# A change to a kernel

A Trainium2 kernel in raw Bass. Each change is traced through the code before it is run; then its result is given, and at the end why.

## The inputs

From the reference program:

~~~python
D_MODEL = 1024
BATCH = 1
SEQ = 256
DEPTH = 2
GRID_W = 64
CTX_LEN = 256
LN_EPS = 1e-5
HEAD_DIM = 64
N_HEADS_A = D_MODEL // (2 * HEAD_DIM)
V_DIM = 2 * HEAD_DIM
QK_W = N_HEADS_A * 2 * HEAD_DIM
V_W = N_HEADS_A * V_DIM
ATTN_OUT = V_W
ATTN_SCALE = HEAD_DIM ** -0.5
Q_BLOCK = 128
ROPE_BASE = 10000.0
ROPE_AXIS_PAIRS = HEAD_DIM // 4
CHUNK = 128
SGU_GROUPS = 4
SGU_W = D_MODEL // 2
SGU_GC = SGU_W // SGU_GROUPS
AB_IN = 2 * QK_W + V_W + 2 * SGU_W
AB_OUT = ATTN_OUT + SGU_W
AB_SPLITS = [QK_W, 2 * QK_W, 2 * QK_W + V_W, 2 * QK_W + V_W + SGU_W]
POOL_WINDOWS = (2, 4, 8, 16)
N_POOL_GROUPS = len(POOL_WINDOWS)
POOL_W = D_MODEL
POOL_GC = POOL_W // N_POOL_GROUPS
P_HEADS = 8
N_KEYS = 128
N_EXPERTS = N_KEYS * N_KEYS
P_TOPK = 16
D_KEY = 256
D_KEY_HALF = D_KEY // 2
PEER_BLOCK = 128
N_MIXERS = 2
N_MOBA = (DEPTH + 1) // 2
N_GDN = DEPTH // 2
MOBA_HEAD_DIM = 128
MOBA_HEADS = D_MODEL // MOBA_HEAD_DIM
MOBA_WIDTH = MOBA_HEADS * MOBA_HEAD_DIM
MOBA_BLOCK = 256
def setup_inputs(seed=0):
    out = dict(first_inputs(seed))
    for name, value in second_inputs(seed + 1).items():
        if name != "x":
            out[name + "_2"] = value
    return out
def setup_inputs(seed=0):
    import zlib
    import numpy as np
    out = dict(_drawn_inputs(seed))
    spreads = {}
    factors = {'ada_b': 2.736,
     'diff_lam': 5.426,
     'diff_norm_g': 7.489,
     'sgu_ln_g': 8.0,
     'sgu_ln_b': 29.767,
     'sgu_b': 7.094,
     'pool_scale': 4.979,
     'ln_g_2': 11.692,
     'ln_b_2': 12.06,
     'gdn_norm_w_2': 49.764}
    for name, (base, spread) in spreads.items():
        noise = np.random.default_rng([zlib.crc32(name.encode()), seed]).standard_normal(out[name].shape)
        drawn = base * np.exp(spread * noise) if base else spread * noise
        out[name] = __import__('jax').numpy.asarray(drawn.astype(out[name].dtype))
    for name, factor in factors.items():
        out[name] = (out[name] * factor).astype(out[name].dtype)
    return out
~~~

## The kernel

This version passes the check below. Parts that the changes do not touch are left out, as marked.

~~~python
import math
import numpy as np
import concourse.bass as bass
from concourse import mybir
F = mybir.dt.float32
U32 = mybir.dt.uint32
ALU = mybir.AluOpType
ACT = mybir.ActivationFunctionType
AX = mybir.AxisListType.X
NEG = -1e30
ALPHA = 4.0 ** 0.25
F16 = mybir.dt.float16
R = mybir.dt.float32r
# ... lines 14 to 19 left out
LEAD = 22
CONST_AT = {}
def constants():
# ... lines 23 to 53 left out
    put("pool", pool.transpose(1, 0, 2, 3).reshape(128, 2048))
    i, j = p[:, None], p[None, :]
    put("causal", np.where(j <= i, 0.0, NEG))
    put("utri", (i <= j) * 1.0)
    put("mD", np.where(j > i, -NEG, 0.0))
    put("mDT", np.where(j < i, NEG, 0.0))
# ... lines 60 to 62 left out
            put("m1", m * 1.0)
        put(f"mt{b}", m.T * 1.0)
# ... lines 65 to 71 stand in the diff
    for name, w in table:
        out[name] = (at, w)
# ... lines 74 to 77 left out
def experts_and(layer, extra):
    out, extra = [(f"up{layer}", n) for n in range(LEAD // 2)], list(extra)
    for n in range(128 - LEAD):
        out.append((f"uv{layer}", n))
        if n % 4 == 3 and extra:
# ... lines 83 to 94 left out
class Signal:
    def __init__(self, sem):
        self.sem, self.n, self.base = sem, 0, 0
    def up(self):
        self.n += 1
        return self.sem
    def at(self, k):
        assert k > 0
        return self.sem, self.base + k
    def now(self):
        return self.sem, self.n
class Signals(dict):
# ... lines 107 to 113 left out
    def of(self, *names):
        return [self[x] for x in names]
# ... lines 116 to 126 left out
def build(nc, w, cst_d, prm_d, rows_d, cnd_d, x_d, xT_d, cT_d, sguw_d, lng_d, out_d):
    pe, dve, act, pool, sp = nc.tensor, nc.vector, nc.scalar, nc.gpsimd, nc.sync
    sg = Signals(nc)
    d, a, g = sg.of("dve_step", "act_step", "pool_step")
    sg.of("ln_loaded", "x_turned", "pe_end", "dve_end", "act_end", "pool_end")
    def sb(name, n, dt=F):
        return nc.alloc_sbuf_tensor(name, [128, n], dt)
    ring = sb("ring", RING * 2048)
    XS = sb("XS", 2048)
    HT = sb("HT", 2048)
    TMP = sb("TMP", 2048)
    GR = sb("GR", 1024)
    LN = sb("LN", 2048)
    CP = sb("CP", CONST_AT["persist_end"][0])
    PR = sb("PR", PRM_N)
    RW = sb("RW", ROW_AT["kept_end"][0])
# ... lines 143 to 148 stand in the diff
    hT = HT[:, :].rearrange("p (c t) -> p c t", c=8)
    lng, lnb = LN[:, 0:1024], LN[:, 1024:2048]
    mod0, modc, mod1 = MOD[:, 0:48], MOD[:, 48:64], MOD[:, 64:112]
    mod2 = [MOD[:, 112:136], MOD[:, 136:160]]
    YB = [[0, 1], [2, 3]]
    def cp(name):
        at, n = CONST_AT[name]
        return CP[:, at:at + n]
    ident, ones, iota, iota16 = cp("ident"), cp("ones"), cp("iota"), cp("iota16")
    def prm(name):
        at, n = PRM_AT[name]
        return PR[:, at:at + n]
    def row(name):
        at, n = ROW_AT[name]
# ... lines 163 to 186 left out
    def read_done(kind, i):
        n = ITEM[kind, i]
        return was_read[n % RING], n // RING + 1
    def sp_ring():
        for n, (kind, i) in enumerate(STREAM):
            s = n % RING
            src = w[kind][i]
            if n >= RING:
                sp.wait_ge(was_read[s], n // RING)
            sp.dma_start(ring[:, s * 2048:s * 2048 + src.shape[1]], src).then_inc(full[s], 16)
    sp_ring()
    meetings = [0]
    def meet():
# ... lines 200 to 206 left out
        for eng in (pe, dve, act, pool):
            for e in ends:
                eng.wait_ge(e.sem, k)
# ... lines 210 to 228 left out
    def transpose4(bank, src, k0=0):
# ... lines 230 to 249 left out
    def dve_ada_end(kind, n, cols, bias, scales):
        dve.wait_ge(*read_done(kind, n))
        dve.tensor_tensor(cols, cols, bias, ALU.add).then_inc(d.up(), 1)
        for s in scales:
            dve.wait_ge(*d.now())
            dve.tensor_scalar(cols[:, s:s + 8], cols[:, s:s + 8], 1.0, None, ALU.add).then_inc(d.up(), 1)
    def dve_gate(cols, work):
        diagonal, = sg.of("gate_diagonal")
        dve.tensor_tensor(work.rearrange("p (c m) -> p c m", c=8), ident.unsqueeze(1).to_broadcast([128, 8, 128]),
                          cols.unsqueeze(2).to_broadcast([128, 8, 128]), ALU.mult).then_inc(diagonal.up(), 1)
    def pe_gate(work, banks):
        diagonal, sums = sg.of("gate_diagonal", "gate_sums")
# ... lines 262 to 264 left out
    def act_gate(banks):
        sums, gate = sg.of("gate_sums", "gate")
        act.wait_ge(*sums.at(1))
# ... lines 268 to 284 stand in the diff
            dve.wait_ge(*sd.at(k))
            dve.reciprocal(rs[:, tb:tb + 1], rs[:, tb:tb + 1]).then_inc(d.up(), 1)
# ... lines 287 to 296 stand in the diff
            dve.tensor_tensor(tmp[:, tb, sl], PS[:, YB[tb][nh], :], GR[:, sl], ALU.mult).then_inc(d.up(), 1)
            dve.wait_ge(*d.now())
            dve.scalar_tensor_tensor(xs[:, tb, sl], xs[:, tb, sl], ALPHA, tmp[:, tb, sl],
                                     ALU.mult, ALU.add).then_inc(d.up(), 1)
            wrote = d.now()
            if late is not None:
                normalize(late, 1)
                late = None
            o = (tb * 2 + nh) * 6
            dve.wait_ge(*wrote)
            dve.bn_stats(st[:, o:o + 6], xs[:, tb, sl]).then_inc(d.up(), 1)
            seen[tb] += 1
            if seen[tb] == 2:
                dve.wait_ge(*d.now())
                dve.bn_aggr(mv[:, 2 * tb:2 * tb + 2], st[:, tb * 12:tb * 12 + 12]).then_inc(d.up(), 1)
                dve.wait_ge(*d.now())
                dve.tensor_scalar(rs[:, tb:tb + 1], mv[:, 2 * tb + 1:2 * tb + 2], 1e-5, None,
# ... lines 314 to 323 stand in the diff
        def root(tb):
            act.wait_ge(*var.at(tb + 1))
            act.sqrt(rs[:, tb:tb + 1], rs[:, tb:tb + 1]).then_inc(sd.up(), 1)
        def scaled(tb):
            act.wait_ge(*nrm.at(tb + 1))
            act.activation(xs[:, tb, :], xs[:, tb, :], ACT.Identity, bias=nm[:, tb:tb + 1],
                           scale=rs[:, tb:tb + 1]).then_inc(scale.up(), 1)
        root(0)
# ... lines 332 to 371 stand in the diff
            dve.tensor_tensor(HL[:, c, :], hT[:, c, :], HH[:, c, :].bitcast(F), ALU.subtract).then_inc(h_lo.up(), 1)
    class Parts:
# ... lines 374 to 376 left out
        def of(self, m):
            s = m % self.n * 2048
            return self.HI[:, s:s + 2048], self.LO[:, s:s + 2048]
    def act_hi(parts, kind, i, m, *slot_free):
        hi, = sg.of("hi")
# ... lines 382 to 384 left out
        act.copy(parts.of(m)[0], slot_of(kind, i)).then_inc(hi.up(), 1)
    def dve_lo(parts, kind, i, m):
        hi, = sg.of("hi")
        h, l = parts.of(m)
        dve.wait_ge(*hi.at(m + 1))
        dve.tensor_tensor(l, slot_of(kind, i), h.bitcast(F), ALU.subtract).then_inc(read_of(kind, i), 1)
    def pool_lo(parts, kind, i, m):
        hi, = sg.of("hi")
        h, l = parts.of(m)
        pool.wait_ge(*hi.at(m + 1))
        pool.tensor_tensor(l, slot_of(kind, i), h.bitcast(F), ALU.subtract).then_inc(read_of(kind, i), 1)
    def pe_rows3(parts, kind, m0, HH, HL, k_first):
        y, = sg.of("y_done")
        group, = sg.of("group")
        for n in range(4):
            hi, lo = parts.of(m0 + n)
            h3, l3 = (z.rearrange("p (c f) -> p c f", c=4) for z in (hi, lo))
            nh, kg = n // 2, n % 2
            pe.wait_ge(*read_done(kind, n))
# ... lines 404 to 435 left out
    def pool_start():
# ... lines 437 to 439 left out
        pool.dma_start(PR[:, :], prm_d).then_inc(fetched["prm"], 16)
# ... lines 441 to 443 left out
        pool.dma_start(hT, xT_d.rearrange("(c p) t -> p c t", p=128)).then_inc(fetched["xT"], 16)
        pool.dma_start(hcT, cT_d.rearrange("(c p) t -> p c t", p=128)).then_inc(fetched["cT"], 16)
        pool_ln(0)
    def act_start():
# ... lines 448 to 453 left out
        act.copy(XH, hT).then_inc(x_hi.up(), 1)
        act.wait_ge(*x_in.at(2))
        act.copy(YH, hcT).then_inc(x_hi.up(), 1)
    def dve_start():
# ... lines 458 to 461 left out
        dve.wait_ge(fetched["prm"], 16)
# ... lines 463 to 475 left out
        dve.tensor_tensor(XL, hT, XH.bitcast(F), ALU.subtract).then_inc(x_lo.up(), 1)
# ... lines 477 to 494 left out
    def pe_ab():
# ... lines 496 to 502 left out
        for n in range(16):
            hi, lo = ab.of(n)
            pe.wait_ge(*read_done("abin", n))
# ... lines 506 to 540 left out
    def dve_ab():
        evac, rot, cos, sin, add = sg.here("evac", "rotated", "rope_cos", "rope_sin", "rope_add")
        def rotate(r):
# ... lines 544 to 546 left out
            if r >= 2:
                dve.wait_ge(*add.at(r - 1))
# ... lines 549 to 552 left out
            dve.tensor_tensor(dst, dst, tm, ALU.add).then_inc(add.up(), 1)
# ... lines 554 to 592 left out
    def dve_sgu():
        lam_sum, lam_exp, var, sd, v, s_done, u = sg.here(
# ... lines 595 to 606 left out
        for tb in range(2):
# ... lines 608 to 611 left out
        dve.tensor_scalar(rs, m2[:, :, 1], 1e-5, None, ALU.add).then_inc(var.up(), 1)
        dve.wait_ge(*sd.at(1))
# ... lines 614 to 616 left out
        for tb in range(2):
# ... lines 618 to 622 left out
            dve.tensor_tensor(gv[:, tb, :], gv[:, tb, :], sgb[:, 512:1024], ALU.add).then_inc(v.up(), 1)
# ... lines 624 to 626 left out
                t = dve.scalar_tensor_tensor(gu[:, tb, sl], PS[:, tb, sl], prm("sgub")[:, g4:g4 + 1],
                                             gu[:, tb, sl], ALU.add, ALU.mult)
            t.then_inc(u.up(), 1)
    def act_sgu():
        lam_sum, lam_exp, var, sd, turned = sg.here("lam_sum", "lam_exp", "sgu_var", "sgu_sd", "sgu_turned")
        act.wait_ge(*lam_sum.at(1))
        act.activation(lam[:, 0:2], lam[:, 0:2], ACT.Exp).then_inc(lam_exp.up(), 1)
        act.wait_ge(*var.at(1))
        act.sqrt(SM[:, 28:30], SM[:, 28:30]).then_inc(sd.up(), 1)
        for tb in range(2):
            act.wait_ge(*turned.at(tb + 1))
            act.copy(catT[:, 8:12, tb * 128:(tb + 1) * 128], PS[:, 2 + tb, :].rearrange("p (g q) -> p g q", g=4))
    def pe_sgu():
        v, s_done, u, turned = sg.here("sgu_v", "sgu_mixed", "sgu_gated", "sgu_turned")
        pe.wait_ge(fetched["sguw"], 16)
        for tb in range(2):
# ... lines 643 to 648 left out
            transpose4(2 + tb, lambda j: gu[:, tb, j * 128:(j + 1) * 128]).then_inc(turned.up(), 1)
# ... lines 650 to 691 left out
    def dve_attention():
        s_, mx, e_, comb, o_, oc = sg.here("scores", "maxima", "exps", "combined", "o_done", "o_kept")
        for step in range(NU + 3):
# ... lines 695 to 706 left out
            if 0 <= u < NU:
# ... lines 708 to 717 left out
                dve.scalar_tensor_tensor(Am, P[:, 0, :], s8[:, 6:7], P[:, 1, :], ALU.mult, ALU.add).then_inc(comb.up(), 1)
# ... lines 719 to 747 left out
    def dve_head_norm():
# ... lines 749 to 754 left out
        dve.tensor_reduce(r, t3, AX, ALU.add).then_inc(d.up(), 1)
        dve.wait_ge(*d.now())
        dve.tensor_scalar(r, r, 1.0 / 128, 1e-5, ALU.mult, ALU.add).then_inc(ms.up(), 1)
# ... lines 758 to 765 left out
    def pe_about():
        normed, tr, kept, y, gate = sg.here("o_normed", "o_turned", "o_in", "y_done", "gate")
# ... lines 768 to 773 left out
        for nh in range(2):
            for kg in range(3):
                pe.wait_ge(*loaded("about", n))
                wt = slot_of("about", n).rearrange("p (c f) -> p c f", c=4)
                for tb in range(2):
                    for c in range(4):
                        kc = kg * 4 + c
                        t = mm(PS[:, YB[tb][nh], :], catT[:, kc, tb * 128:(tb + 1) * 128], wt[:, c, :], kc == 0, kc == 11)
                    if kg == 2 and tb == 0:
                        t.then_inc(y.up(), 1)
                t.then_inc(read_of("about", n), 1)
                n += 1
    def dve_about():
        y, = sg.here("y_done")
        dve_head_norm()
# ... lines 789 to 795 stand in the diff
        act.wait_ge(*ms.at(1))
# ... lines 797 to 801 left out
        act_ln()
# ... lines 803 to 809 stand in the diff
    sg.stage()
    HEADS = 8
    BIG = -3.0e38
# ... lines 813 to 819 stand in the diff
        HH, HL = (ar.get("h_part", 2048, "p (c t) -> p c t", dt=R, c=8) for _ in range(2))
# ... lines 821 to 825 left out
        wq, up_, uv, down_, keys = (f"{x}{layer}" for x in ("wq", "up", "uv", "down", "keys"))
        at = [0]
# ... lines 828 to 839 left out
        order = ([GR[:, 256 * i:256 * i + 256] for i in range(4)] + [LN[:, 256 * i:256 * i + 256] for i in range(8)]
# ... lines 841 to 881 left out
        def pe_up(s):
            if s >= LEAD:
                pe.wait_ge(*u_lo.at(s - LEAD // 2 + 1))
            elif s % 2:
                pe.wait_ge(*read_done(up_, s // 2))
# ... lines 887 to 891 left out
            for c in range(8):
                t = mm3(PS[:, 6 + s % 2, 0:256], (h3[:, c, :], l3[:, c, :]), (HH[:, c, :], HL[:, c, :]), c == 0, c == 7)
            t.then_inc(up_d.up(), 1)
        def act_gelu(s):
# ... lines 896 to 901 stand in the diff
                act_u(j, up_, j // 2, j % 2)
# ... lines 903 to 922 left out
        def pe_route():
            pe.wait_ge(*read_done(keys, 0))
            pe.wait_ge(*h_lo.at(4))
            for h in range(HEADS):
# ... lines 927 to 930 left out
                pe.wait_ge(*read_done(wq, h))
                for b in range(2):
# ... lines 933 to 935 left out
                    projT3(hi_, lo_, b, HH, HL, PS[:, i % 4, 0:256]).then_inc(group.up(), 1)
# ... lines 937 to 948 left out
            for n, src in enumerate((x1, x2, E)):
                if n == 2:
                    pe.wait_ge(*best.at(2))
                for tb in range(2):
                    t = pe.transpose(PS[:, n, tb * 128:(tb + 1) * 128], src[:, tb * 128:(tb + 1) * 128], ident)
# ... lines 954 to 956 left out
        def act_route():
# ... lines 958 to 964 stand in the diff
                if h + 1 < HEADS:
# ... lines 966 to 1008 left out
        def dve_finish(h):
            dve.wait_ge(*eq_m.at(h + 1))
            for s, dst in enumerate((x1, x2)):
                es = eS[h % 2][:, s * 512:(s + 1) * 512].rearrange("p (t k a) -> p t k a", t=2, k=16)
                d3 = dst.rearrange("p (t h k) -> p t h k", t=2, h=8)[:, :, h, :]
                t = dve.tensor_reduce(d3, es, AX, ALU.add)
            if h == HEADS - 1:
                t.then_inc(best.up(), 1)
# ... lines 1017 to 1026 stand in the diff
                eq_ = eS[h % 2]
                dve.wait_ge(*s_in.at(h + 1))
# ... lines 1029 to 1035 left out
                dve.tensor_tensor(c1.rearrange("p (t a b) -> p t a b", t=2, a=16),
                                  t4[:, :, 0, :].unsqueeze(3).to_broadcast([128, 2, 16, 16]),
                                  t4[:, :, 1, :].unsqueeze(2).to_broadcast([128, 2, 16, 16]), ALU.add).then_inc(d.up(), 1)
# ... lines 1039 to 1059 left out
            dve.tensor_reduce(rr, e3, AX, ALU.add).then_inc(d.up(), 1)
# ... lines 1061 to 1064 left out
            dve.wait_ge(*d.now())
            dve.tensor_tensor(e3, e3, rr.unsqueeze(2).to_broadcast([128, 16, 16]), ALU.mult).then_inc(best.up(), 1)
# ... lines 1067 to 1073 stand in the diff
                if h == HEADS - 1:
                    for j in LEAD_AT["before"]:
# ... lines 1076 to 1083 left out
            for j in LEAD_AT["after"]:
# ... lines 1085 to 1103 left out
        def act_rows(q):
# ... lines 1105 to 1109 left out
            act.activation(rows(q), rows(q), ACT.Relu, bias=1.0, scale=-1.0, saturate=False).then_inc(rows_act.up(), 1)
# ... lines 1111 to 1193 left out
        def pe_down(s):
# ... lines 1195 to 1197 left out
            if s < N0:
                pe.wait_ge(*read_done(uv, s))
            elif (s - N0) % 2:
                pe.wait_ge(*read_done(down_, (s - N0) // 2))
# ... lines 1202 to 1267 left out
        def dve_experts():
# ... lines 1269 to 1287 left out
            for s in range(128):
# ... lines 1289 to 1300 left out
                if s == N0 + 15:
                    dve.wait_ge(*w_d.at(NPART * NG))
# ... lines 1303 to 1309 stand in the diff
                if FIRST_ROWS[q] == "pool":
# ... lines 1311 to 1316 left out
            for s in range(128):
                if pool_extra and s + 1 == pool_extra[0]:
                    pool_extra[1]()
# ... lines 1320 to 1326 left out
                if s == N0 + 15:
                    pool.wait_ge(*c_d.at(N0 + 15))
                    pool_ln(2 * layer + 1)
# ... lines 1330 to 1334 left out
        act_experts()
# ... lines 1336 to 1342 stand in the diff
        sg.stage()
    def dve_cond():
        dve_ada_end("ada1", 23, mod1, prm("ab1"), (8, 32))
    def pool_cond():
        pool.wait_ge(*read_done("ada1", 23))
        pool.dma_start(CR[:, :], cnd_d[2].partition_broadcast(128)).then_inc(fetched["c2"], 16)
# ... lines 1349 to 1355 stand in the diff
    pl = Parts(ar)
    HH, HL = (ar.get("h_part", 2048, "p (c t) -> p c t", dt=R, c=8) for _ in range(2))
# ... lines 1358 to 1361 left out
    def pe_pool():
        group, evac, mixed, m_in, e_mm, e_in, h_lo, e_lo = sg.here(
            "group", "evac", "mixed", "m_in", "e_done", "e_in", "h_lo", "e_lo")
        gate, = sg.here("gate")
        pe.wait_ge(*h_lo.at(4))
        for n in range(4):
            hi, lo = pl.of(n)
            pe.wait_ge(*read_done("pin", n))
            for tb in range(2):
                projR3(hi, lo, tb, HH, HL, PS[:, 2 * n + tb, 0:256]).then_inc(group.up(), 1)
# ... lines 1372 to 1374 left out
        for c in range(8):
            if c == 6:
                pe.wait_ge(*gate.at(1))
# ... lines 1378 to 1391 left out
        pe_rows3(pl, "pout", 4, HH, HL, lambda tb: pe.wait_ge(*e_lo.at(4)))
    def act_pool():
        group, evac, mixed, m_in, e_mm, e_in, e_hi = sg.here("group", "evac", "mixed", "m_in", "e_done", "e_in", "e_hi")
# ... lines 1395 to 1401 stand in the diff
            for tb in range(2):
                act.wait_ge(*group.at(2 * n + tb + 1))
                act.copy(z[:, tb, n * 256:(n + 1) * 256], PS[:, 2 * n + tb, 0:256]).then_inc(evac.up(), 1)
        act_hi(pl, "pout", 0, 4, *group.at(6))
# ... lines 1406 to 1409 left out
        for c in range(8):
            act.wait_ge(*(e_mm.at(c + 1) if c < 7 else read_done("pgrp", 0)))
            act.activation(eT[:, c, :], PS[:, c, 0:256], ACT.Copy, scale=prm("psc")[:, c:c + 1]).then_inc(e_in.up(), 1)
            if c % 2:
                act.wait_ge(*e_in.at(c + 1))
                act.copy(HH[:, c - 1:c + 1, :], eT[:, c - 1:c + 1, :]).then_inc(e_hi.up(), 1)
        act_hi(pl, "pout", 1, 5, *group.at(8))
        for n in (2, 3):
            act_hi(pl, "pout", n, 4 + n, *rows3_end(n - 2, 8))
# ... lines 1419 to 1426 stand in the diff
            dve.wait_ge(*e_hi.at(q + 1))
            c = slice(2 * q, 2 * q + 2)
# ... lines 1429 to 1442 stand in the diff
    pool_pool()
# ... lines 1444 to 1447 left out
    dve.wait_ge(*sg["cond2"].now())
# ... lines 1449 to 1455 stand in the diff
    mo = Parts(ar, 3)
    HH, HL = (ar.get("h_part", 2048, "p (c t) -> p c t", dt=R, c=8) for _ in range(2))
# ... lines 1458 to 1463 left out
    def pe_moba():
        group, evac, h_lo = sg.here("group", "evac", "h_lo")
        pe.wait_ge(*h_lo.at(4))
        for n in range(16):
            hi, lo = mo.of(n)
            pe.wait_ge(*read_done("min", n))
            for b in range(2):
# ... lines 1471 to 1474 left out
                t = projR3(hi, lo, b, HH, HL, out) if 8 <= n < 12 else projT3(hi, lo, b, HH, HL, out)
# ... lines 1476 to 1478 left out
    def act_moba():
        group, evac = sg.here("group", "evac")
# ... lines 1481 to 1487 stand in the diff
                hi(n + 2)
            for b in range(2):
# ... lines 1490 to 1495 left out
                elif n < 12:
                    act.copy(va[:, b, (n - 8) * 256:(n - 7) * 256], src).then_inc(evac.up(), 1)
                else:
                    act.activation(zT[:, h, :], src, ACT.Silu).then_inc(evac.up(), 1)
# ... lines 1500 to 1515 stand in the diff
    dve_moba()
    pool_moba()
    meet()
    gate_moba = sg["gate"].now()
# ... lines 1520 to 1525 left out
    def pe_moba2():
        s_, s_in, nrm, tr, kept, o_, oc, o_lo = sg.here(
            "scores", "s_in", "normed", "p_turned", "p_kept", "o_done", "o_kept", "o_lo")
        for step in range(NU + 3):
# ... lines 1530 to 1537 left out
            if 0 <= u < NU:
                h, qb = UNITS[u]
                pe.wait_ge(*nrm.at(u + 1))
# ... lines 1541 to 1557 left out
    def dve_moba2():
        s_, s_in, mx, e_, nrm, o_, oc, o_hi, o_lo, y = sg.here(
# ... lines 1560 to 1562 left out
        for step in range(NU + 3):
            u = step
            if u < NU:
# ... lines 1566 to 1574 left out
                else:
                    dve.tensor_tensor(Sm[:, 0:128], PS[:, u % 3, 0:128], cm, ALU.add).then_inc(s_in.up(), 1)
                dve.wait_ge(*s_in.at(u + 1))
                if u >= 4:
                    dve.wait_ge(*nrm.at(u - 3))
# ... lines 1580 to 1583 left out
            if 0 <= u < NU:
# ... lines 1585 to 1590 left out
                dve.tensor_scalar(Sm[:, 0:nk], Sm[:, 0:nk], s4[:, 3:4], None, ALU.mult).then_inc(nrm.up(), 1)
            u = step - 3
            if 0 <= u < NU:
# ... lines 1594 to 1597 left out
                if h % 2 and qb:
                    c = slice(h - 1, h + 1)
                    dve.wait_ge(*o_hi.at(h // 2 + 1))
                    dve.tensor_tensor(HL[:, c, :], oT[:, c, :], HH[:, c, :].bitcast(F), ALU.subtract).then_inc(o_lo.up(), 1)
            if step in OUT_AT:
                n = OUT_AT[step]
                h_, l_ = mo.of(16 + n)
                dve.wait_ge(*sg["out_hi"].at(n + 1))
                dve.tensor_tensor(l_, slot_of("mout", n), h_.bitcast(F), ALU.subtract).then_inc(read_of("mout", n), 1)
        for n in (2, 3):
# ... lines 1608 to 1614 stand in the diff
        def out(n):
# ... lines 1616 to 1618 left out
            act.copy(mo.of(16 + n)[0], slot_of("mout", n)).then_inc(out_hi.up(), 1)
        for step in range(NU + 3):
# ... lines 1621 to 1637 left out
            if 0 <= u < NU:
                h, qb = UNITS[u]
                if h % 2 and qb:
                    act.wait_ge(*oc.at(u + 1))
                    act.copy(HH[:, h - 1:h + 1, :], oT[:, h - 1:h + 1, :]).then_inc(o_hi.up(), 1)
# ... lines 1643 to 1646 left out
        act_ln()
# ... lines 1648 to 1654 stand in the diff
    sg.stage()
# ... lines 1656 to 1665 left out
    gd = Parts(ar2, 3)
    HH, HL = (ar2.get("h_part", 2048, "p (c t) -> p c t", dt=R, c=8) for _ in range(2))
    def gc(name):
        at, n = CONST_AT[name]
# ... lines 1670 to 1693 left out
    def pe_gdn():
# ... lines 1695 to 1704 left out
        for tb in range(2):
# ... lines 1706 to 1708 left out
        for n in range(16):
            hi, lo = gd.of(n)
            pe.wait_ge(*read_done("gin", n))
# ... lines 1712 to 1735 left out
    def act_gdn():
        group, evac, sq, ssum, sum_in, conv, root = sg.here(
            "group", "evac", "squares", "sums", "sums_in", "convolved", "roots")
        a_in, b_in, g_sp, g_ea, d_diff, d_exp, eps_in = sg.here(
            "a_biased", "b_in", "softplus", "a_exp", "d_diff", "d_exp", "eps_in")
# ... lines 1741 to 1747 stand in the diff
        act.activation(c3(be), ab_[:, :, 1, :], ACT.Sigmoid).then_inc(b_in.up(), 1)
        act.wait_ge(*a_in.at(2))
        act.activation(sp2, sp1, ACT.Exp, scale=-1.0).then_inc(a.up(), 1)
# ... lines 1751 to 1754 left out
        for n in range(16):
            if n + 2 < 16:
                hi(n + 2)
            while done < min(2 * n, 24):
                act.wait_ge(*conv.at(done + 1))
# ... lines 1760 to 1766 left out
            for b in range(2):
# ... lines 1768 to 1774 left out
                if i >= 4:
                    act.wait_ge(*conv.at(i - 3))
# ... lines 1777 to 1780 left out
            if n == 6:
                act.wait_ge(*d_diff.at(1))
                act.activation(D, D, ACT.Exp, scale=-1.0)
# ... lines 1784 to 1792 left out
    def dve_gdn():
# ... lines 1794 to 1800 stand in the diff
                          ALU.add).then_inc(a_in.up(), 1)
# ... lines 1802 to 1807 left out
        dve.tensor_tensor(xa, xa, sp2, ALU.add).then_inc(d.up(), 1)
# ... lines 1809 to 1815 left out
        for c in cvs:
# ... lines 1817 to 1822 stand in the diff
                dve_lo(gd, "gin", n + 2, n + 2)
            for b in range(2):
# ... lines 1825 to 1830 left out
                for j in (2, 1):
                    dve.wait_ge(*d.now())
                    dve.scalar_tensor_tensor(y, cv[:, j:j + 256], cw[:, i, j:j + 1], y, ALU.mult, ALU.add).then_inc(d.up(), 1)
                dve.wait_ge(*d.now())
                dve.scalar_tensor_tensor(y, cv[:, 0:256], cw[:, i, 0:1], y, ALU.mult, ALU.add).then_inc(conv.up(), 1)
# ... lines 1836 to 1866 left out
            if n in NORM_AT:
# ... lines 1868 to 1871 left out
                dve.wait_ge(*d.now())
# ... lines 1873 to 1879 stand in the diff
    pe_gdn()
# ... lines 1881 to 1979 left out
    def dve_inverse():
# ... lines 1981 to 1993 left out
        dve.tensor_tensor(Xm, b16(ident), Xm, ALU.subtract).then_inc(x0.up(), 1)
# ... lines 1995 to 1998 left out
        dve.tensor_tensor(Ym[:, 0:8, :], b16(ident, 8), Ym[:, 0:8, :], ALU.subtract).then_inc(y0v.up(), 1)
# ... lines 2000 to 2023 left out
    def pool_inverse():
# ... lines 2025 to 2030 left out
        pool.tensor_tensor(Ym[:, 8:16, :], b16(ident, 8), Ym[:, 8:16, :], ALU.subtract).then_inc(y0p.up(), 1)
# ... lines 2032 to 2043 left out
    HH, HL = (ar3.get("h_part", 2048, "p (c t) -> p c t", dt=R, c=8) for _ in range(2))
# ... lines 2045 to 2047 left out
    def head_mm(bank, x, y, at_x, at_y, first=True, last=True):
# ... lines 2049 to 2051 left out
    def pe_delta():
        u_mm, w_mm, s_mm, o_mm, v_mm = sg.here("u_done", "w_done", "state_done", "o_done", "v_done")
        u_in, w_in, s_in, v_in, o_in, nrm, tr = sg.here(
# ... lines 2055 to 2081 left out
        for c in range(2):
            pe.wait_ge(*nrm.at(c + 1))
            for hh in range(2):
                transpose4(4 + 2 * c + hh, lambda j: OS[:, 8 * c + 4 * hh + j, :]).then_inc(tr.up(), 1)
        pe.wait_ge(*sg["gate"].at(1))
        pe_rows3(go, "gout", 0, HH, HL, lambda tb: pe.wait_ge(*h_lo.at(2 * tb + 2)))
    def act_delta():
# ... lines 2089 to 2101 left out
        def hi(c):
            for hh in range(2):
                dst = (slice(None), slice(4 * hh, 4 * hh + 4), slice(128 * c, 128 * c + 128))
                act.wait_ge(*tr.at(2 * c + hh + 1))
                act.copy(HH[dst], b4(4 + 2 * c + hh)).then_inc(o_hi.up(), 1)
# ... lines 2107 to 2130 left out
    def dve_delta():
        w_mm, w_in, sq, ms, rms, nrm, tr, o_hi, o_lo, v_in, y = sg.here(
            "w_done", "w_in", "o_squares", "o_ms", "o_rms", "normed", "o_turned", "o_hi", "o_lo", "v_in", "y_done")
        def normed(c):
# ... lines 2135 to 2137 left out
            dve.tensor_reduce(r, s3, AX, ALU.add).then_inc(d.up(), 1)
            dve.wait_ge(*d.now())
            dve.tensor_scalar(r, r, 1.0 / 128, 1e-6, ALU.mult, ALU.add).then_inc(ms.up(), 1)
# ... lines 2141 to 2145 left out
            dve.tensor_tensor(o3, o3, Z3[:, cs, :], ALU.mult).then_inc(nrm.up(), 1)
        def lo(c):
            for hh in range(2):
                dst = (slice(None), slice(4 * hh, 4 * hh + 4), slice(128 * c, 128 * c + 128))
                dve.wait_ge(*o_hi.at(2 * c + hh + 1))
                dve.tensor_tensor(HL[dst], b4(4 + 2 * c + hh), HH[dst].bitcast(F), ALU.subtract).then_inc(o_lo.up(), 1)
# ... lines 2152 to 2156 left out
        dve_gate(mod2[1][:, 16:24], CR[:, :])
        lo(0)
        normed(1)
        lo(1)
# ... lines 2161 to 2175 stand in the diff
def turned_items(wm):
    n = wm.shape[1]
    return wm.T.reshape(n // 256, 2, 128, 1024).transpose(0, 2, 1, 3).reshape(n // 256, 128, 2048)
def half_items(wm):
    kk = wm.shape[0]
    return wm.reshape(kk // 512, 4, 128, 2, 512).transpose(3, 0, 2, 1, 4).reshape(-1, 128, 2048)
def column(v):
    return v.reshape(-1, 128).T
# ... lines 2184 to 2193 left out
def prepare(a, nc):
# ... lines 2195 to 2201 left out
    for l in range(2):
# ... lines 2203 to 2210 left out
        two = lambda z: z.reshape(LEAD // 2, 2, 128, 1024).transpose(0, 2, 1, 3).reshape(LEAD // 2, 128, 2048)
# ... lines 2212 to 2214 left out
    w["about"] = give("w_about", half_items(a["ab_w_out"][0]))
    w["pin"] = give("w_pin", cols_items(a["pool_w_in"][0]))
    w["pgrp"] = give("w_pgrp", a["pool_w_grp"][0].reshape(4, 2, 128, 256).transpose(2, 0, 1, 3).reshape(1, 128, 2048))
    w["pout"] = give("w_pout", half_items(a["pool_w_out"][0]))
    w["min"] = give("w_min", cols_items(a["moba_w_in_2"][0]))
    w["mout"] = give("w_mout", half_items(a["moba_w_out_2"][0]))
# ... lines 2221 to 2235 stand in the diff
         give("lns", lns))
    return arrays, r
~~~

## The check

Each version is built for the chip and then run in the instruction-level simulator with its race detector on. The run must end, and the outputs must be finite and agree with the reference within bounds. A version can fail by a data race, a semaphore race, a deadlock, NaN or inf, wrong values, a read of memory that it has not written, or a refusal by the build. The simulator fills memory that was never written with NaN and refuses most reads of bytes that still belong to an earlier tile.

## Change 1, to the kernel above

~~~diff
--- before.py
+++ after.py
@@ -65,7 +65,7 @@
     put("gdn_end", np.zeros((128, 0)))
     return np.ascontiguousarray(np.concatenate(cols, 1))
 PRM = [("ab0", 48), ("ab1", 48), ("a20", 24), ("a21", 24),
-       ("sgub", 4), ("psc", 8), ("conv", 96)]
+       ("sgub", 4), ("psc", 8), ("conv", 96), ("lng", 40), ("lnb", 40)]
 ROWS = [("lam", 256), ("dng", 128), ("alog", 8), ("dt", 8), ("nw", 128), ("kept_end", 0), ("sg", 512), ("sb", 512)]
 def offsets(table):
     at, out = 0, {}
@@ -143,6 +143,7 @@
     MOD = sb("MOD", 48 + 16 + 48 + 48)
     SM = sb("SM", 64)
     CR = sb("CR", 1024)
+    FM = sb("FM", 16)
     PS = nc.alloc_psum_tensor("PS", [128, 8, 512], F)
     xs = XS[:, :].rearrange("p (t d) -> p t d", t=2)
     tmp = TMP[:, :].rearrange("p (t d) -> p t d", t=2)
@@ -268,17 +269,26 @@
         act.copy(GR[:, 0:512], PS[:, banks[0], :])
         act.copy(GR[:, 512:1024], PS[:, banks[1], :]).then_inc(gate.up(), 1)
     def pool_ln(i):
-        ln, = sg.of("ln_loaded")
+        ln, moved = sg.of("ln_loaded", "ln_done")
+        if i:
+            pool.wait_ge(*moved.now())
         for j in range(2):
             src = lng_d[2 * i + j:2 * i + j + 1, :].rearrange("a d -> (a d)").partition_broadcast(128)
             pool.dma_start(LN[:, 1024 * j:1024 * j + 1024], src).then_inc(ln.sem, 16)
     TILES = [(0, 0), (1, 0), (0, 1), (1, 1)]
     def ln_parts():
         return SM[:, 0:24], SM[:, 24:28], SM[:, 28:30], SM[:, 30:32]
-    def dve_ln(i, y_of, order=TILES, gated=None):
+    def dve_ln(i, y_of, order=TILES, gated=None, mod=None):
         st, mv, rs, nm = ln_parts()
-        gate, ln, var, sd, nrm, scale, gain, moved = sg.of(
-            "gate", "ln_loaded", "ln_var", "ln_sd", "ln_shift", "ln_scaled", "ln_gain", "ln_done")
+        gate, var, sd, nrm, moved = sg.of("gate", "ln_var", "ln_sd", "ln_shift", "ln_done")
+        if mod:
+            sc, sh = mod
+            dve.tensor_tensor(FM[:, 0:8], prm("lng")[:, 8 * i:8 * i + 8], sc, ALU.mult).then_inc(d.up(), 1)
+            dve.tensor_tensor(FM[:, 8:16], prm("lnb")[:, 8 * i:8 * i + 8], sc, ALU.mult).then_inc(d.up(), 1)
+            dve.wait_ge(*d.now())
+            dve.tensor_tensor(FM[:, 8:16], FM[:, 8:16], sh, ALU.add).then_inc(d.up(), 1)
+        if i:
+            dve.wait_ge(*moved.now())
         dve.wait_ge(*(gated or gate.at(1)))
         seen, late = [0, 0], None
         def normalize(tb, k):
@@ -287,10 +297,6 @@
             dve.wait_ge(*d.now())
             dve.tensor_scalar(nm[:, tb:tb + 1], mv[:, 2 * tb:2 * tb + 1], rs[:, tb:tb + 1], -1.0,
                               ALU.mult, ALU.mult).then_inc(nrm.up(), 1)
-            if k == 2:
-                dve.wait_ge(*scale.at(2))
-                dve.wait_ge(ln.sem, 32 * (i + 1))
-                dve.tensor_tensor(xs[:, tb, :], xs[:, tb, :], lng, ALU.mult).then_inc(d.up(), 1)
         for k, (tb, nh) in enumerate(order):
             sl = slice(nh * 512, nh * 512 + 512)
             dve.wait_ge(*y_of(k))
@@ -314,10 +320,16 @@
                                   ALU.add).then_inc(var.up(), 1)
                 late = tb
         normalize(late, 2)
-        dve.wait_ge(*gain.at(1))
-        dve.tensor_tensor(xs[:, 0, :], xs[:, 0, :], lnb, ALU.add).then_inc(moved.up(), 1)
-        dve.wait_ge(*d.now())
-        dve.tensor_tensor(xs[:, 1, :], xs[:, 1, :], lnb, ALU.add).then_inc(moved.up(), 1)
+    def dve_ln_gain(i, after):
+        ln, moved = sg.of("ln_loaded", "ln_done")
+        dve.wait_ge(ln.sem, 32 * (i + 1))
+        for tb in range(2):
+            dve.wait_ge(*after(tb))
+            dve.tensor_tensor(xs[:, tb, :], xs[:, tb, :], lng, ALU.mult).then_inc(d.up(), 1)
+            dve.wait_ge(*d.now())
+            dve.tensor_tensor(xs[:, tb, :], xs[:, tb, :], lnb, ALU.add).then_inc(moved.up(), 1)
+    def turned_of(i):
+        return lambda tb: (sg["x_turned"].sem, 2 * i + tb + 1)
     def act_ln():
         st, mv, rs, nm = ln_parts()
         var, sd, nrm, scale = sg.of("ln_var", "ln_sd", "ln_shift", "ln_scaled")
@@ -332,40 +344,37 @@
         scaled(0)
         root(1)
         scaled(1)
-    def pool_ln_gain(i):
-        ln, scale, gain = sg.of("ln_loaded", "ln_scaled", "ln_gain")
-        pool.wait_ge(*scale.at(1))
-        pool.wait_ge(ln.sem, 32 * (i + 1))
-        pool.tensor_tensor(xs[:, 0, :], xs[:, 0, :], lng, ALU.mult).then_inc(gain.up(), 1)
     def pe_turn():
-        moved, turned = sg.of("ln_done", "x_turned")
+        scale, turned = sg.of("ln_scaled", "x_turned")
         for tb in range(2):
-            pe.wait_ge(*moved.at(tb + 1))
+            pe.wait_ge(*scale.at(tb + 1))
             for c in range(8):
                 at = c % 2 * 256 + tb * 128
-                t = pe.transpose(PS[:, c // 2, at:at + 128], xs[:, tb, c * 128:(c + 1) * 128], ident)
+                t = pe.transpose(PS[:, 4 + c // 2, at:at + 128], xs[:, tb, c * 128:(c + 1) * 128], ident)
             t.then_inc(turned.up(), 1)
-    def act_hT(i, sc, sh, HH):
+    def act_hT(i, HH):
+        sc, sh = FM[:, 0:8], FM[:, 8:16]
         turned, h_dve, h_hi = sg.of("x_turned", "h_dve", "h_hi")
         act.wait_ge(turned.sem, 2 * (i + 1))
         for q in range(4):
             if q % 2:
                 for c in (2 * q, 2 * q + 1):
-                    act.activation(hT[:, c, :], PS[:, q, c % 2 * 256:c % 2 * 256 + 256], ACT.Identity,
+                    act.activation(hT[:, c, :], PS[:, 4 + q, c % 2 * 256:c % 2 * 256 + 256], ACT.Identity,
                                    bias=sh[:, c:c + 1], scale=sc[:, c:c + 1]).then_inc(a.up(), 1)
                 act.wait_ge(*a.now())
             else:
                 act.wait_ge(*h_dve.at(q // 2 + 1))
             act.copy(HH[:, 2 * q:2 * q + 2, :], hT[:, 2 * q:2 * q + 2, :]).then_inc(h_hi.up(), 1)
-    def dve_hT(i, sc, sh, HH, HL):
+    def dve_hT(i, HH, HL):
+        sc, sh = FM[:, 0:8], FM[:, 8:16]
         turned, h_dve, h_hi, h_lo = sg.of("x_turned", "h_dve", "h_hi", "h_lo")
         dve.wait_ge(turned.sem, 2 * (i + 1))
         for q in range(4):
             if q % 2 == 0:
                 c = 2 * q
-                dve.tensor_scalar(hT[:, c, :], PS[:, q, 0:256], sc[:, c:c + 1], sh[:, c:c + 1], ALU.mult, ALU.add)
+                dve.tensor_scalar(hT[:, c, :], PS[:, 4 + q, 0:256], sc[:, c:c + 1], sh[:, c:c + 1], ALU.mult, ALU.add)
                 c = 2 * q + 1
-                dve.tensor_scalar(hT[:, c, :], PS[:, q, 256:512], sc[:, c:c + 1], sh[:, c:c + 1],
+                dve.tensor_scalar(hT[:, c, :], PS[:, 4 + q, 256:512], sc[:, c:c + 1], sh[:, c:c + 1],
                                   ALU.mult, ALU.add).then_inc(h_dve.up(), 1)
             dve.wait_ge(*h_hi.at(q + 1))
             c = slice(2 * q, 2 * q + 2)
@@ -789,7 +798,8 @@
         dve.wait_ge(*sg["o_turned"].at(4))
         dve_gate(mod0[:, 16:24], TMP[:, 0:1024])
         dve.wait_ge(fetched["x"], 16)
-        dve_ln(0, lambda k: read_done("about", 3 * (k // 2) + 2) if k % 2 else y.at(k // 2 + 1))
+        dve_ln(0, lambda k: read_done("about", 3 * (k // 2) + 2) if k % 2 else y.at(k // 2 + 1),
+               mod=(mod0[:, 32:40], mod0[:, 24:32]))
     def act_about():
         ms, rms, tr, kept = sg.here("o_ms", "o_rms", "o_turned", "o_in")
         r = SM[:, 0:16]
@@ -803,7 +813,6 @@
     pe_about()
     dve_about()
     act_about()
-    pool_ln_gain(0)
     pe_turn()
     meet()
     ar.close()
@@ -813,7 +822,7 @@
     N0 = 128 - LEAD
     NG = 256 // GT
     FIRST_ROWS = ["act" if q % 4 == 2 else "pool" if q % 8 in (1, 4, 7) else "dve" for q in range(NG)]
-    def peer(layer, sc, sh, gate_cols, extra, pool_extra=None, act_extra=None):
+    def peer(layer, gate_cols, next_mod, extra, pool_extra=None, act_extra=None):
         ar = Arena()
         sp_ = Parts(ar)
         HI, LO = sp_.HI, sp_.LO
@@ -896,6 +905,8 @@
             act.wait_ge(*up_d.at(s + 1))
             if s >= NGS:
                 act.wait_ge(*c_d.at(s - NGS + 1))
+            elif s == 0:
+                act.wait_ge(*sg["ln_done"].at(2))
             act.activation(gelu_at(s), PS[:, 6 + s % 2, 0:256], ACT.Gelu_apprx_tanh).then_inc(gelu.up(), 1)
         def act_lead(j):
             if j < LEAD:
@@ -958,7 +969,7 @@
             def hi_of(h):
                 act_hi(sp_, wq, h, h, *(group.at(2 * h - 2) if h >= 2 else ()))
             hi_of(0)
-            act_hT(2 * layer, sc, sh, HH)
+            act_hT(2 * layer, HH)
             act.wait_ge(*loaded(keys, 0))
             act.copy(kc_, slot_of(keys, 0)).then_inc(read_of(keys, 0), 1)
             for h in range(HEADS):
@@ -1017,10 +1028,12 @@
             else:
                 t.then_inc(d.up(), 1)
         def dve_route():
-            dve_hT(2 * layer, sc, sh, HH, HL)
+            dve_hT(2 * layer, HH, HL)
+            dve_lo(sp_, wq, 0, 0)
             for h in range(HEADS):
                 if h == 0:
                     dve_lo(sp_, wq, 1, 1)
+                    dve_ln_gain(2 * layer, turned_of(2 * layer))
                 S1, S2 = sS[h % 2]
                 TSh, TIh, TIf, BPh, PU, PF = tS[h % 2]
                 c1, c2 = cS[h % 2]
@@ -1067,7 +1080,6 @@
             dve.wait_ge(*g_hi.at(1))
             dve.tensor_tensor(gT[:, 1, :], gf, gT[:, 0, :], ALU.subtract).then_inc(g_lo.up(), 1)
         def pool_route():
-            pool_lo(sp_, wq, 0, 0)
             for h in range(HEADS):
                 if 1 <= h and h + 1 < HEADS:
                     pool_lo(sp_, wq, h + 1, h + 1)
@@ -1303,7 +1315,7 @@
                     dve_gate(gate_cols, TMP[:, 0:1024])
             assert not extra
             dve_ln(2 * layer + 1, lambda k: y_d.at(1) if k < 2 else down_d.at(128),
-                   [(tb, nh) for tb in range(2) for nh in range(2)])
+                   [(tb, nh) for tb in range(2) for nh in range(2)], mod=next_mod)
         def pool_experts():
             pool.wait_ge(*g_lo.at(1))
             for q in range(NG):
@@ -1336,7 +1348,6 @@
         dve_experts()
         pool_experts()
         act_ln()
-        pool_ln_gain(2 * layer + 1)
         pe_turn()
         meet()
         ar.close()
@@ -1349,7 +1360,7 @@
     def act_cond():
         act.wait_ge(fetched["c2"], 16)
         act.activation(CR[:, :], CR[:, :], ACT.Silu).then_inc(sg["cond2"].up(), 1)
-    peer(0, mod0[:, 32:40], mod0[:, 24:32], mod0[:, 40:48],
+    peer(0, mod0[:, 40:48], (mod1[:, 8:16], mod1[:, 0:8]),
          [lambda n=n: dve_ada("ada1", n, CR[:, :], mod1) for n in range(24)] + [dve_cond, lambda: None],
          (99, pool_cond), (103, act_cond))
     ar = Arena()
@@ -1395,7 +1406,7 @@
         def hi(n):
             act_hi(pl, "pin", n, n, *(group.at(2 * n - 2) if n >= 2 else ()))
         hi(0)
-        act_hT(1, mod1[:, 8:16], mod1[:, 0:8], HH)
+        act_hT(1, HH)
         for n in range(4):
             if n + 1 < 4:
                 hi(n + 1)
@@ -1419,8 +1430,11 @@
         act_ln()
     def dve_pool():
         e_hi, e_lo, y, evac = sg.here("e_hi", "e_lo", "y_done", "evac")
-        dve_hT(1, mod1[:, 8:16], mod1[:, 0:8], HH, HL)
-        for n in range(1, 4):
+        dve_hT(1, HH, HL)
+        for n in range(2):
+            dve_lo(pl, "pin", n, n)
+        dve_ln_gain(1, turned_of(1))
+        for n in range(2, 4):
             dve_lo(pl, "pin", n, n)
         dve_gate(mod1[:, 16:24], TMP[:, 0:1024])
         for q in range(4):
@@ -1429,14 +1443,12 @@
             dve.tensor_tensor(HL[:, c, :], eT[:, c, :], HH[:, c, :].bitcast(F), ALU.subtract).then_inc(e_lo.up(), 1)
         for n in (1, 2, 3):
             dve_lo(pl, "pout", n, 4 + n)
-        dve_ln(2, lambda k: y.at(k + 1))
+        dve_ln(2, lambda k: y.at(k + 1), mod=(mod1[:, 32:40], mod1[:, 24:32]))
     def pool_pool():
         pool.dma_start(pm.rearrange("p b g t -> p (b g t)"),
                        cst_d[:, CONST_AT["pool"][0]:CONST_AT["pool"][0] + 2048]).then_inc(fetched["pool"], 16)
-        pool_lo(pl, "pin", 0, 0)
         pool_ln(2)
         pool_lo(pl, "pout", 0, 4)
-        pool_ln_gain(2)
     pe_pool()
     act_pool()
     dve_pool()
@@ -1449,7 +1461,7 @@
     def dve_mod2():
         for l in range(2):
             dve_ada_end(f"ad2{l}", 11, mod2[l], prm(f"a2{l}"), (8,))
-    peer(1, mod1[:, 32:40], mod1[:, 24:32], mod1[:, 40:48],
+    peer(1, mod1[:, 40:48], (mod2[0][:, 8:16], mod2[0][:, 0:8]),
          [lambda n=n, l=l: dve_ada(f"ad2{l}", n, CR[:, :], mod2[l]) for l in range(2) for n in range(12)]
          + [dve_mod2, lambda: None])
     ar = Arena()
@@ -1481,7 +1493,7 @@
         def hi(n):
             act_hi(mo, "min", n, n, *(group.at(2 * n - 4) if n >= 3 else ()))
         hi(0)
-        act_hT(3, mod2[0][:, 8:16], mod2[0][:, 0:8], HH)
+        act_hT(3, HH)
         hi(1)
         for n in range(16):
             if n + 2 < 16:
@@ -1500,16 +1512,18 @@
             if n == 8:
                 act_gate([6, 7])
     def dve_moba():
-        dve_hT(3, mod2[0][:, 8:16], mod2[0][:, 0:8], HH, HL)
+        dve_hT(3, HH, HL)
+        dve_lo(mo, "min", 0, 0)
         dve_lo(mo, "min", 1, 1)
         for n in range(16):
             if n + 2 < 16:
                 dve_lo(mo, "min", n + 2, n + 2)
+            if n == 0:
+                dve_ln_gain(3, turned_of(3))
             if n == 8:
                 dve_gate(mod2[0][:, 16:24], TMP[:, 0:1024])
     def pool_moba():
         pool.dma_start(cm, cst_d[:, CONST_AT["causal"][0]:CONST_AT["causal"][0] + 128]).then_inc(fetched["causal"], 16)
-        pool_lo(mo, "min", 0, 0)
         pool_ln(4)
     pe_moba()
     act_moba()
@@ -1608,7 +1622,7 @@
             h_, l_ = mo.of(16 + n)
             dve.wait_ge(*sg["out_hi"].at(n + 1))
             dve.tensor_tensor(l_, slot_of("mout", n), h_.bitcast(F), ALU.subtract).then_inc(read_of("mout", n), 1)
-        dve_ln(4, lambda k: y.at(k + 1), gated=gate_moba)
+        dve_ln(4, lambda k: y.at(k + 1), gated=gate_moba, mod=(mod2[1][:, 8:16], mod2[1][:, 0:8]))
     def act_moba2():
         mx, e_, tr, kept, o_, oc, o_hi, out_hi = sg.here(
             "maxima", "exps", "p_turned", "p_kept", "o_done", "o_kept", "o_hi", "out_hi")
@@ -1648,7 +1662,6 @@
     pe_moba2()
     dve_moba2()
     act_moba2()
-    pool_ln_gain(4)
     pe_turn()
     meet()
     ar.close()
@@ -1741,7 +1754,7 @@
         def hi(n):
             act_hi(gd, "gin", n, n, *(group.at(2 * n - 4) if n >= 3 else ()))
         hi(0)
-        act_hT(4, mod2[1][:, 8:16], mod2[1][:, 0:8], HH)
+        act_hT(4, HH)
         ab_ = PS[:, 7, 0:32].rearrange("p (t s h) -> p t s h", t=2, s=2)
         act.activation(ea, row("alog"), ACT.Exp).then_inc(g_ea.up(), 1)
         act.wait_ge(*a_in.at(1))
@@ -1794,7 +1807,8 @@
         evac, conv, a_in, b_in, g_sp, g_ea, g_in, cum, gcol, dbank, dread, d_diff, d_exp, root, eps_in = sg.here(
             "evac", "convolved", "a_biased", "b_in", "softplus", "a_exp", "g_ready", "cumulated", "g_cols", "d_done",
             "d_read", "d_diff", "d_exp", "roots", "eps_in")
-        dve_hT(4, mod2[1][:, 8:16], mod2[1][:, 0:8], HH, HL)
+        dve_hT(4, HH, HL)
+        dve_lo(gd, "gin", 0, 0)
         ab_ = PS[:, 7, 0:32].rearrange("p (t s h) -> p t s h", t=2, s=2)
         dve.wait_ge(*read_done("gab", 0))
         dve.tensor_tensor(c3(xa), ab_[:, :, 0, :], row("dt").unsqueeze(1).to_broadcast([128, 2, 8]),
@@ -1817,6 +1831,7 @@
             dve.memset(c[:, 0:3], 0.0).then_inc(d.up(), 1)
         zeros = d.now()
         dve_lo(gd, "gin", 1, 1)
+        dve_ln_gain(4, turned_of(4))
         dve.wait_ge(*zeros)
         for n in range(16):
             if n + 2 < 16 and n in (0, 3, 6, 9, 12):
@@ -1873,7 +1888,6 @@
                 dve.scalar_tensor_tensor(y, y, 128.0 ** -0.5 if k < 4 else 1.0, z_, ALU.mult, ALU.mult).then_inc(d.up(), 1)
     def pool_gdn():
         pool.dma_start(GC, cst_d[:, gc0:CONST_AT["gdn_end"][0]]).then_inc(fetched["gdn"], 16)
-        pool_lo(gd, "gin", 0, 0)
         for n in range(16):
             if n + 2 < 16 and n not in (0, 3, 6, 9, 12):
                 pool_lo(gd, "gin", n + 2, n + 2)
@@ -2161,15 +2175,16 @@
         for n in (1, 2, 3):
             dve_lo(go, "gout", n, n)
         dve_ln(5, lambda k: y.at(k + 1))
+        dve_ln_gain(5, lambda tb: sg["ln_scaled"].at(tb + 1))
     pe_delta()
     act_delta()
     dve_delta()
     pool_lo(go, "gout", 0, 0)
-    pool_ln_gain(5)
     stored = nc.alloc_semaphore("stored")
-    sp.wait_ge(*sg["ln_done"].at(2))
-    sp.dma_start(out_d.rearrange("(t p) d -> p t d", p=128), xs).then_inc(stored, 16)
-    sp.wait_ge(stored, 16)
+    for tb in range(2):
+        sp.wait_ge(*sg["ln_done"].at(tb + 1))
+        sp.dma_start(out_d[tb * 128:(tb + 1) * 128, :], xs[:, tb, :]).then_inc(stored, 16)
+    sp.wait_ge(stored, 32)
 def cols_items(wm, width=256):
     kk, n = wm.shape
     return wm.reshape(kk // 128, 128, n // width, width).transpose(2, 1, 0, 3).reshape(n // width, 128, -1)
@@ -2221,15 +2236,16 @@
     w["gin"] = give("w_gin", cols_items(a["gdn_w_in_2"][0][:, :4096]))
     w["gab"] = give("w_gab", cols_items(a["gdn_w_in_2"][0][:, 4096:], 16))
     w["gout"] = give("w_gout", half_items(a["gdn_w_out_2"][0]))
+    lns = np.stack([v for l in range(2) for n in range(2) for v in (a["ln_g"][l, n], a["ln_b"][l, n])]
+                   + [v for l in range(2) for v in (a["ln_g_2"][l], a["ln_b_2"][l])])
     prm = np.concatenate([
         column(a["ada_b"][0]), column(a["ada_b"][1]), column(a["ada_b_2"][0]), column(a["ada_b_2"][1]),
         a["sgu_b"][0].T, column(a["pool_scale"][0]),
-        a["gdn_conv_w_2"][0].reshape(4, 24, 128).transpose(2, 1, 0).reshape(128, 96)], 1)
+        a["gdn_conv_w_2"][0].reshape(4, 24, 128).transpose(2, 1, 0).reshape(128, 96),
+        column(np.concatenate(lns[0:10:2])), column(np.concatenate(lns[1:10:2]))], 1)
     rows = np.concatenate([
         a["diff_lam"][0].reshape(-1), a["diff_norm_g"][0], a["gdn_a_log_2"][0], a["gdn_dt_bias_2"][0],
         a["gdn_norm_w_2"][0], a["sgu_ln_g"][0], a["sgu_ln_b"][0]])
-    lns = np.stack([v for l in range(2) for n in range(2) for v in (a["ln_g"][l, n], a["ln_b"][l, n])]
-                   + [v for l in range(2) for v in (a["ln_g_2"][l], a["ln_b_2"][l])])
     r = (w, give("cst", cst), give("prm", prm), give("rows", rows),
          give("conds", np.stack([a["c"][0], a["c_ctx"], a["c_2"][0]])), give("x", a["x"][0]), give("xT", a["x"][0].T),
          give("cT", a["ctx"][0].T), give("sguw", a["sgu_w"][0].transpose(2, 0, 1).reshape(128, 512)),
~~~

### Trace

1. Hunks in order.
 - PRM gains `lng` and `lnb`, 40 columns each.
 - `FM`, 16 fp32 columns in SBUF, is new.
 - `pool_ln` waits for `ln_done` when `i` is nonzero.
 - `dve_ln` gets `mod`, writes FM, and loses gain and bias. `dve_ln_gain` and `turned_of` take those over.
 - `pool_ln_gain` goes.
 - `pe_turn` waits on `ln_scaled` and writes banks 4 to 7. `act_hT` and `dve_hT` read those banks and take scale and shift from FM.
 - `peer` has a new signature. `act_gelu(0)` waits for `ln_done`.
 - Item 0 of wq, pin, min and gin moves from `pool_lo` to `dve_lo`.
 - `dve_ln_gain` calls enter each following stage.
 - The final store is split in two. `prepare` builds `lns` earlier and appends columns.

2. Algebra and layout. The old h was (x̂·g + b)·sc + sh. FM[0:8] = g·sc and FM[8:16] = b·sc + sh, the same value. `lns` has 8 + 4 = 12 rows of 1024, with pair i at rows 2i and 2i+1. `lns[0:10:2]` gives gains 0 to 4: 5120 values, and `column` makes [128, 40]. `8 * i` to `8 * i + 8` for i = 4 ends at 40. The host columns follow `conv`, as in PRM. i = 5 passes no `mod`. The growth is 320 + 64 = 384 bytes per partition, small.

3. Are the FM inputs final? For i = 0, `mod0` already served `dve_gate(mod0[:, 16:24], ...)`. In peer 0, `dve_cond` adds the bias, waits, does columns 8:16, waits, then does 32:40 with no wait. `dve_ln(1)` reads 8:16 and 0:8, both behind a wait. In peer 1, `dve_mod2` handles l = 0 first, and the `d.now()` wait of l = 1 covers its scale operation. `assert not extra` puts these before `dve_ln`. The `prm` bytes were awaited by DVE with `fetched["prm"], 16`.

4. FM write after read. `dve_ln(1)` rewrites FM while ACT read it in `act_hT(0)` in the same stage. ACT waits `a.now()` after its last activation, then copies with `h_hi` 4. DVE waited for `h_hi.at(4)`. DVE's own reads at q = 2 raise `h_dve`, which ACT awaited before `h_hi` 3. FM's add waits for both products, and later `dve.wait_ge(*d.now())` lines cover the add before `nrm`. ACT waits on `nrm`, and `meet()` follows.

5. Does `pe_turn` meet someone in banks 4 to 7? It starts tb = 0 after `ln_scaled` 1, while DVE may still read PS of tb 1. `YB = [[0, 1], [2, 3]]` keeps those reads in banks 2 and 3, so moving the transposes to 4 to 7 is what keeps them apart. ACT is past its gelu and gate reads by program order, and `scaled(0)` reads only SBUF. In `dve_ln` DVE reads no bank above 3. The Trainium skill's PSUM page makes any two engines in one bank and quadrant an error. The hT phase has DVE in 4 and 6 and ACT in 5 and 7, disjoint.

6. Does the next stage's PE overwrite banks 4 to 7 before hT is read? `pe_pool` and `pe_moba` wait `h_lo.at(4)`; `pe_route` does too, and the up products need HH and HL. `h_lo` 4 follows `h_hi` 4, which follows the ACT reads of bank 7. In `pe_gdn` the `gab` product lands in PS[:, 7, 0:32], now also a transposed bank. Its wait is left out. That product contracts all eight chunks, and chunks 6 and 7 exist only after ACT has read bank 7, so a wait that covers its data orders it after that read too.

7. XS ordering. Could gain overwrite xs before transposition? `turned_of(i)` gives 2i+1 and 2i+2 on `x_turned`, matching one increment per tb per turn. Gain multiplies, waits, adds, raises `ln_done`. `dve_ln(i)` for i > 0 waits `moved.now()`: 2 for i = 1, 4 for i = 2, 10 for i = 5, as gain i−1 is emitted earlier. x̂ is gained once per layer, so the residual is the same.

8. LN ordering.
 - `pool_ln(1)` is emitted in `pool_experts`, after `dve_route`: `moved.now()` is 2.
 - `pool_pool()` comes after `dve_pool()`: the value is 4 for `pool_ln(2)`.
 - `pool_moba()` comes after `dve_moba()`: the value is 8 for `pool_ln(4)`.
 - The call of `pool_ln(5)` is left out, so its emission place cannot be checked.
 - Gain i waits 32(i+1), all increments of both DMAs, which is the full completion the skill's DMA page asks for.
 - In `peer`, gelu slots lie in LN. Gelu 0 waits `ln_done.at(2)`, and ACT's later gelus issue behind that wait. Reloading waits `c_d.at(N0 + 15)` as before.

9. Is there a cycle through gelu 0? DVE reaches gain after hT and wq lo 0 and 1. Those need hi 1 and 2. ACT issues `hi_of(0)`, hT, the keys copy, then `hi_of(h + 1)` first in the loop. hi 1 has no group wait, as `h >= 2` is false. Gain then needs only LN and `x_turned`, both from earlier work. For pin, `hi(1)` is at n = 0. For min, DVE's lo 2 before gain needs `hi(2)`, which has no group wait since n < 3. For gin, lo 1 is likewise free. None waits on Pool's new wait.

10. Moved lo items. Slot 0 of LO is written by DVE at m = 0 and by Pool at m = 2 in wq. Pool waits hi 3, and ACT issued that copy after `group.at(2)`, which follows PE's use and therefore `read_done`. Each item still raises its read semaphore once. Pool's lo operands were SBUF and remain legal on DVE.

11. Semaphore bases. `at` uses `base`. The rebasing body is left out, but `gate.at(1)` and `hi.at(m + 1)` are reused per stage, so rebasing happens at each stage, including between gdn (hi up to 16) and `gout` (m = 0). Gain 4 thus precedes the delta base of 10, and the store waits for 11 and 12. `ln_scaled.at(tb + 1)` orders gain 5 after ACT's write of xs[tb]. The stores send rows tb·128 onward from `xs[:, tb, :]`, and 32 is the sum of both DMAs. In peer 1 the base is 4, so gelu waits for 6, which is gain 2.

12. Weighing. No fault was followed to failure. The riskiest accesses are bank 7 in gdn, closed if the product's left-out wait covers chunks 6 and 7, and the LN reuse by gelu, closed by `sg["ln_done"].at(2)`. The hidden place of `pool_ln(5)` leaves some residue. The forecast is that the version runs to its end and agrees with the reference.

Verdict before the run: it passes the check (chance of passing: 83 in 100).

### Result

The version passed the check. It also gave the right result on a Trainium2 chip.

## Why change 1 passed

A near version failed with a data race:

~~~text
PsumBankConflict: PSUM bank conflict (core 0): PE WRITE(PS) and the earlier DVE READ(PS) both use PSUM bank 3, partitions 0-31, and nothing orders them: the earlier instruction is DVE instruction #1495 and engine PE is only synchronized with DVE instructions through #1493.
Prior Instruction I-15914 : DVE TensorTensor wait:S[down_done73]>=128 out=[dt.float32@TMP_set+1536:[[2048, 128], [1, 512]]] in=[dt.float32@PS_set+1536:[[4096, 128], [1, 512]], dt.float32@GR_set+512:[[1024, 128], [1, 512]]] op=AluOpType.mult  update:S[dve_step1]++1
[cut]
~~~

From that version to this one:

~~~diff
--- before.py
+++ after.py
@@ -351,5 +351,5 @@
             for c in range(8):
                 at = c % 2 * 256 + tb * 128
-                t = pe.transpose(PS[:, c // 2, at:at + 128], xs[:, tb, c * 128:(c + 1) * 128], ident)
+                t = pe.transpose(PS[:, 4 + c // 2, at:at + 128], xs[:, tb, c * 128:(c + 1) * 128], ident)
             t.then_inc(turned.up(), 1)
     def act_hT(i, HH):
@@ -360,5 +360,5 @@
             if q % 2:
                 for c in (2 * q, 2 * q + 1):
-                    act.activation(hT[:, c, :], PS[:, q, c % 2 * 256:c % 2 * 256 + 256], ACT.Identity,
+                    act.activation(hT[:, c, :], PS[:, 4 + q, c % 2 * 256:c % 2 * 256 + 256], ACT.Identity,
                                    bias=sh[:, c:c + 1], scale=sc[:, c:c + 1]).then_inc(a.up(), 1)
                 act.wait_ge(*a.now())
@@ -373,7 +373,7 @@
             if q % 2 == 0:
                 c = 2 * q
-                dve.tensor_scalar(hT[:, c, :], PS[:, q, 0:256], sc[:, c:c + 1], sh[:, c:c + 1], ALU.mult, ALU.add)
+                dve.tensor_scalar(hT[:, c, :], PS[:, 4 + q, 0:256], sc[:, c:c + 1], sh[:, c:c + 1], ALU.mult, ALU.add)
                 c = 2 * q + 1
-                dve.tensor_scalar(hT[:, c, :], PS[:, q, 256:512], sc[:, c:c + 1], sh[:, c:c + 1],
+                dve.tensor_scalar(hT[:, c, :], PS[:, 4 + q, 256:512], sc[:, c:c + 1], sh[:, c:c + 1],
                                   ALU.mult, ALU.add).then_inc(h_dve.up(), 1)
             dve.wait_ge(*h_hi.at(q + 1))
~~~

The easiest place to break is `pe_turn`. It now waits for `ln_scaled` rather than `ln_done`, so the transposes of tb 0 can start while DVE is still working on tb 1.

In the peer stages the order is (0,0), (0,1), (1,0), (1,1). `normalize(late, 1)` for tb 0 runs inside the trip of (1,0). ACT can then scale tb 0 and release PE before DVE issues the product of (1,1), which reads `PS[:, YB[tb][nh], :]`, bank 3.

The near version's message names that pair. DVE #1495 waits for `down_done73` at 128, reads `PS_set+1536` (3 × 512, bank 3) and writes `TMP_set+1536` (tb 1, nh 1). PE is ordered only through #1493. The PE write is likely a tb 0 transpose of chunk 6 or 7, which `c // 2` puts in bank 3.

Here the target is `PS[:, 4 + c // 2, at:at + 128]`, banks 4 to 7, while `YB = [[0, 1], [2, 3]]` keeps DVE's reads in 0 to 3. Both hT readers moved along. The deciding rule is in the message: two engines in one bank and quadrant need an order. The Trainium skill's PSUM page says the same, and that the chip raises an error instead of stalling. The near version on a chip: not run.

The trace in hindsight. The forecast was right. Step 5 decided it: it set the early start of tb 0 against DVE's reads and found the banks disjoint. It did not note that only the peer order leaves the product of (1,1) after tb 0's `nrm`; with `TILES`, that product comes first.

Step 9 is false in "None waits on Pool's new wait". Gain i, for i from 1 to 4, waits for `ln.sem` at 32(i+1), and `pool_ln(i)` issues those DMAs behind `moved.now()`. It stays free of a cycle because that value counts only earlier gains.

Step 6 on the gab product, step 8 on `pool_ln(5)` and step 11 on rebasing rested on left-out lines. The result settles these for this version.

To carry over. When a PE write to PSUM is released by an earlier signal, list what the other engine issues after that signal in every loop order used, and check that the banks it still reads differ from those PE writes.
